# A change to a kernel

A Trainium2 kernel in Tile. Each change is traced through the code before it is run; then its result is given, and at the end why.

## The inputs

From the reference program:

~~~python
D_MODEL = 1024
BATCH = 1
SEQ = 256
DEPTH = 2
GRID_W = 64
CTX_LEN = 256
EPS = 1e-6
N_HEADS = 8
HEAD_DIM = 64
V_DIM = 2 * HEAD_DIM
QK_W = N_HEADS * 2 * HEAD_DIM
ATTN_W = N_HEADS * V_DIM
ROPE_HALF = HEAD_DIM // 2
ROPE_BASE = 10000.0
Q_BLOCK = 128
POOL_SIZES = (2, 4, 8, 16)
N_POOL_GROUPS = 4
POOL_W = D_MODEL
POOL_G = POOL_W // N_POOL_GROUPS
CONV_W = D_MODEL
CONV_K = 3
N_BRANCH = 3
N_MOD = 6
N_KEYS = 128
N_EXPERTS = N_KEYS * N_KEYS
PEER_HEADS = 8
PEER_TOPK = 16
PEER_QDIM = 256
PEER_HALF = PEER_QDIM // 2
PEER_CHUNK = 128
Q_OFF = 0
K_OFF = Q_OFF + QK_W
V_OFF = K_OFF + QK_W
POOL_OFF = V_OFF + ATTN_W
CIN_OFF = POOL_OFF + POOL_W
CB_OFF = CIN_OFF + CONV_W
CC_OFF = CB_OFF + CONV_W
GATE_OFF = CC_OFF + CONV_W
IN_W = GATE_OFF + N_BRANCH * D_MODEL
PLE_DIM = 256
MIX_WIDTH = D_MODEL
RET_HEAD_DIM = 128
RET_HEADS = (MIX_WIDTH // 2) // RET_HEAD_DIM
RET_WIDTH = RET_HEADS * RET_HEAD_DIM
MOBA_HEAD_DIM = 128
MOBA_WIDTH = MOBA_HEADS * MOBA_HEAD_DIM
def setup_inputs(seed=0):
    out = dict(first_inputs(seed))
    for name, value in second_inputs(seed + 1).items():
        if name != "x":
            out[name + "_2"] = value
    return out
def setup_inputs(seed=0):
    import zlib
    import numpy as np
    out = dict(_drawn_inputs(seed))
    spreads = {}
    factors = {'q_norm_g': 5.734,
     'k_norm_g': 5.631,
     'lam_vecs': 2.861,
     'attn_norm_g': 4.069,
     'pool_scale': 3.441,
     'norm_g_2': 2.954,
     'ret_norm_g_2': 6.261,
     'q_norm_g_2': 8.0,
     'k_norm_g_2': 8.0,
     'ple_norm_g_2': 15.82}
    for name, (base, spread) in spreads.items():
        noise = np.random.default_rng([zlib.crc32(name.encode()), seed]).standard_normal(out[name].shape)
        drawn = base * np.exp(spread * noise) if base else spread * noise
        out[name] = __import__('jax').numpy.asarray(drawn.astype(out[name].dtype))
    for name, factor in factors.items():
        out[name] = (out[name] * factor).astype(out[name].dtype)
    return out
~~~

## The kernel

This version passes the check below. Parts that the changes do not touch are left out, as marked.

~~~python
# ... lines 1 to 5 stand in the diff
from concourse import mybir
from concourse.masks import make_identity
F32 = mybir.dt.float32
F32R = mybir.dt.float32r
F16 = mybir.dt.float16
I32 = mybir.dt.int32
U32 = mybir.dt.uint32
AF = mybir.ActivationFunctionType
ALU = mybir.AluOpType
AX = mybir.AxisListType
PSUM = bass.MemoryType.PSUM
DRAM = bass.MemoryType.DRAM
P = 128
D = 1024
KD = 8
# ... lines 21 to 23 left out
NH = 8
POOL_SIZES = (2, 4, 8, 16)
TOPK = 16
SPANS = [TOPK // (a + 1) for a in range(TOPK)]
NCAND = sum(SPANS)
GSTAGE = 32
# ... lines 30 to 45 left out
def _layout(a):
# ... lines 47 to 62 left out
    o["cols"] = np.concatenate(cols, axis=1)
# ... lines 64 to 66 left out
    rows = np.concatenate(rows)
    o["rows"] = np.broadcast_to(rows, (P, rows.size))
    o["lam"] = np.broadcast_to(a["lam_vecs"].reshape(-1), (P, DEPTH * 256))
    for l in range(DEPTH):
        rows = np.concatenate([a["q_norm_g_2"][l], a["k_norm_g_2"][l]])
        o[f"rows2{l}"] = np.broadcast_to(rows, (P, 256))
    for l in range(DEPTH):
        w = a["w_in"][l]
        s = [w[:, i * D:(i + 1) * D] for i in range(10)]
        q, k, v, pool, cin, cb, cv, g0, g1, g2 = s
        ch = lambda m: _chunks(m)
# ... lines 78 to 84 stand in the diff
            _pairs(conv), _pairs(co), wide, pw, _pairs(mix), _pairs(ch(a["w_out"][l])),
            _pairs(ch(a["peer_wq"][l]))], axis=0)
        o[f"keys{l}"] = a["peer_keys"][l].transpose(3, 0, 1, 2).reshape(P, 16 * P)
        u = a["peer_u"][l].reshape(P, P, KD, P).transpose(1, 3, 2, 0).reshape(P, P, 1024)
        o[f"u{l}"] = _pairs(u)
        o[f"v{l}"] = _pairs(a["peer_v"][l].reshape(P, P, 1024).transpose(1, 0, 2))
        w = a["w_in_2"][l]
        s = [w[:, i * 512:(i + 1) * 512] for i in range(8)]
        rq, rk, rv, rz, mq, mk, mv, mz = s
        wide = np.concatenate([_wide(m) for m in (mq, mk, mv, rq, rk, rv)], axis=0)
        zs = np.concatenate([ch(mz), ch(rz)], axis=0)
        wp = _chunks(a["w_ple_2"][l]).transpose(1, 0, 2).reshape(1, P, 2048)
        o[f"wb{l}"] = np.concatenate([
            wp, wide, _pairs(zs), _pairs(ch(a["w_out_2"][l])), _pairs(ch(a["w_ple_gate_2"][l]))], axis=0)
        o[f"p{l}"] = a["p_2"][l, 0].T.reshape(2, P, 256).transpose(1, 0, 2)
    i = np.arange(256)
    inv = (10000.0 ** (-np.arange(16, dtype=f) / 16)).astype(f)
    ang = np.concatenate([(i // 64).astype(f)[:, None] * inv, (i % 64).astype(f)[:, None] * inv], axis=1)
    r1 = np.stack([np.cos(ang), np.sin(ang)], axis=1).astype(f)
    o["rope1"] = r1.reshape(2, P, 64).transpose(1, 0, 2)
    inv = (10000.0 ** (-np.arange(64, dtype=f) / 64)).astype(f)
    ang = i.astype(f)[:, None] * inv
    r2 = np.stack([np.cos(ang), np.sin(ang)], axis=1).astype(f)
    o["rope2"] = r2.reshape(2, P, 128).transpose(1, 0, 2)
    ic = np.zeros((4, 256), f)
    for g, wn in enumerate(POOL_SIZES):
        lo = wn // 2
        ic[g] = 1.0 / (np.clip(i + wn - lo, 0, 256) - np.clip(i - lo, 0, 256))
    o["invcnt"] = np.broadcast_to(ic, (P, 4, 256))
    lg = np.log1p(-np.power(2.0, -5.0 - np.arange(4)))
    rel = np.arange(256)[None, :] - np.arange(P)[:, None]
    dec = np.where(rel >= 0, np.exp(lg[:, None, None] * np.maximum(rel, 0)), 0.0) * P ** -0.5
    o["decay"] = dec.transpose(1, 0, 2).astype(f)
    dist = np.maximum(i[:, None] - i[None, :], 0)
    nf = np.maximum(dist, 1).astype(f)
    large = 16 + (np.log(nf / f(16)).astype(f) / f(math.log(2048 / 16)) * f(16)).astype(np.int32)
    bucket = np.where(dist < 16, dist, np.minimum(large, 31))
    o["bias"] = a["rel_bias_2"][bucket].reshape(2, P, 256, 4).transpose(1, 3, 0, 2)
# ... lines 123 to 128 stand in the diff
        self.dbg = dbg or {}
    def dumpqkv(self, l, h, Q, KT, V):
        nt = Q.shape[1]
        self.dump(f"Q{l}_{h}", Q)
        self.dump(f"K{l}_{h}", KT)
        self.dump(f"V{l}_{h}", V)
    def dump(self, name, ap):
# ... lines 136 to 151 left out
    def units(self, arr, first, count):
        for n in range(count):
            yield from self.wload(arr[first + n])
# ... lines 155 to 161 left out
    def chunk_mm(self, unit, xh, xl, t0, t1, nk=KD, koff=0):
        ps = self.pm.tile([P, 512], F32, tag="mm", name="ps_mm")
        wh, wl = unit
        o = ps[:, :t1 - t0]
        self.mm3(o, [(wh[:, k * P:(k + 1) * P], wl[:, k * P:(k + 1) * P],
                      xh[:, koff + k, t0:t1], xl[:, koff + k, t0:t1]) for k in range(nk)])
        return o
    def split(self, hi, lo, src, dve=False):
        nc = self.nc
        if dve:
            nc.vector.tensor_copy(hi, src)
        else:
            nc.scalar.activation(hi, src, AF.Copy)
        nc.vector.tensor_tensor(lo, src, hi.bitcast(F32), op=ALU.subtract)
# ... lines 176 to 179 left out
            sq = self.sp.tile([P, 512], F32, tag="t2k", name="sq")
            nc.scalar.activation(sq[:, :t], h[:, k, :t], AF.Square)
            nc.tensor.matmul(ps[:, :t], self.ones, sq[:, :t], start=(k == 0), stop=(k == KD - 1))
        ms = self.sp.tile([P, 512], F32, tag="t2k", name="ms")
        y = self.sp.tile([P, 512], F32, tag="t2k", name="y")
        z = self.sp.tile([P, 512], F32, tag="t2k", name="z")
# ... lines 186 to 197 left out
        xh = self.xp.tile([P, KD, 512], F32R, tag="xh", name="xh")
        xl = self.xp.tile([P, KD, 512], F32R, tag="xl", name="xl")
        for k in range(KD):
            n1 = self.sp.tile([P, 512], F32, tag="t2k", name="n1")
# ... lines 202 to 210 left out
    def small_rstd(self, out, ss, n, k):
        nc = self.nc
        nc.gpsimd.tensor_scalar(out, ss, 1.0 / n, EPS, op0=ALU.mult, op1=ALU.add)
        nc.gpsimd.tensor_tensor(out, out, self.mhalf[:, :k], op=ALU.pow)
    def consts(self, tmp):
# ... lines 216 to 225 left out
        self.ident = cp.tile([P, P], F32, name="ident", tag="ident")
# ... lines 227 to 252 left out
        nc.scalar.activation(self.sc, cc, AF.Tanh, scale=0.5)
# ... lines 254 to 257 left out
        self.half = {}
        for l in range(DEPTH):
            hc = cp.tile([P, 24], F32, name=f"hconv{l}", tag=f"hconv{l}")
            nc.vector.tensor_scalar(hc, self.col["conv", l], 0.5, None, op0=ALU.mult)
            self.half["conv", l] = hc
            hp = cp.tile([P, 8], F32, name=f"hpsc{l}", tag=f"hpsc{l}")
            nc.vector.tensor_scalar(hp, self.col["psc", l], 0.5, None, op0=ALU.mult)
# ... lines 265 to 267 left out
            nc.vector.tensor_scalar(ha, self.col["ang", l], 0.5 * (1.0 - lam_init), None, op0=ALU.mult)
# ... lines 269 to 282 left out
            lam = cp.tile([P, 1], F32, name=f"lam{l}", tag=f"lam{l}")
            nc.vector.tensor_scalar(lam, dots[:, 0:1], dots[:, 1:2], lam_init, op0=ALU.subtract, op1=ALU.add)
            self.half["lam", l] = lam
            for nm in ("q", "k"):
# ... lines 287 to 295 left out
                self.half["rc" + nm, l], self.half["rs" + nm, l] = c_, s_
    def modulation(self, l, ms):
        nc, g = self.nc, self.g
        for m in ms:
            ps = []
            for i in range(2):
                p_ = self.pm.tile([P, 512], F32, tag="mm", name="ps_mod")
                for kq in range(2):
                    raw = self.wp.tile([P, 2048], F32, tag="wraw", name="wraw_m", bufs=self.nraw)
                    nc.sync.dma_start(raw, g["wmod"][l, (m * 2 + i) * 2 + kq])
                    for q in range(4):
# ... lines 307 to 312 stand in the diff
                nc.scalar.activation(sb, ps[i], AF.Copy)
                for j in range(4):
                    nc.tensor.matmul(pp[:, i * 4 + j, :], sb[:, j * P:(j + 1) * P], self.sel, start=True, stop=True)
            b = self.col["bmod", l][:, m * 8:(m + 1) * 8]
            nc.vector.tensor_tensor(self.mod[:, l, m], pp, b[:, :, None].to_broadcast([P, KD, 2]), op=ALU.add)
            if m in (1, 4):
# ... lines 319 to 339 stand in the diff
            nc.vector.tensor_tensor(u[:, :ns, 1:257], v3(cs[:, :T]), v3(pin), op=ALU.mult)
            y = self.sp.tile([P, 512], F32, tag="t2k", name="yc")
            yv = v3(y[:, :T])
            nc.vector.tensor_scalar(yv, u[:, :ns, 0:256], tap[:, c:c + 1], None, op0=ALU.mult)
            for i in (1, 2):
                nc.vector.scalar_tensor_tensor(yv, u[:, :ns, i:i + 256], tap[:, i * 8 + c:i * 8 + c + 1], yv,
# ... lines 346 to 352 stand in the diff
        for c in range(8):
# ... lines 354 to 361 stand in the diff
            ps = self.pm.tile([P, 512], F32, tag="mm", name="ps_wide")
            terms = []
            for k in range(KD):
                wh, wl = parts[k // 2]
                s = slice((k % 2) * 512, (k % 2 + 1) * 512)
                terms.append((xh[:, k, tt * P:(tt + 1) * P], xl[:, k, tt * P:(tt + 1) * P], wh[:, s], wl[:, s]))
            self.mm3(ps, terms)
            yield tt, ps
    def qk_head(self, l, nm, ps, t2):
        nc = self.nc
        sq = self.sp.tile([P, 512], F32, tag="t2k", name="qsq")
        nc.scalar.activation(sq, ps, AF.Square)
        ss = self.tp.tile([P, 8], F32, tag="s8", name="qss")
        nc.vector.tensor_reduce(ss, sq.rearrange("p (a b) -> p a b", b=64), axis=AX.X, op=ALU.add)
        rs = self.tp.tile([P, 8], F32, tag="s8", name="qrs")
        self.small_rstd(rs, ss, 64, 8)
        xr = self.sp.tile([P, 512], F32, tag="t2k", name="qxr")
        v3 = lambda ap: ap.rearrange("p (a b) -> p a b", b=64)
        v4 = lambda ap: ap.rearrange("p (t a b) -> p t a b", t=2, b=64)
        nc.vector.tensor_tensor(v3(xr), v3(ps), rs[:, :, None].to_broadcast([P, 8, 64]), op=ALU.mult)
        if t2 >= 1:
            gr = self.row[nm + "g", l]
            nc.gpsimd.tensor_tensor(v3(xr), v3(xr), gr[:, None, :].to_broadcast([P, 8, 64]), op=ALU.mult)
            return xr
        o = self.sp.tile([P, 512], F32, tag="t2k", name="qo")
        tm = self.sp.tile([P, 512], F32, tag="t2k", name="qtm")
        c_, s_ = self.half["rc" + nm, l], self.half["rs" + nm, l]
        nc.gpsimd.tensor_tensor(v4(o), v4(xr), c_[:, :, None, :].to_broadcast([P, 2, 4, 64]), op=ALU.mult)
        for a in range(2):
            nc.vector.tensor_tensor(v4(tm)[:, :, :, 32 * a:32 * a + 32], v4(xr)[:, :, :, 32 - 32 * a:64 - 32 * a],
                                    s_[:, :, None, 32 * a:32 * a + 32].to_broadcast([P, 2, 4, 32]), op=ALU.mult)
        nc.vector.tensor_tensor(o, o, tm, op=ALU.add)
        return o
    def narrow_mm(self, piece, xh, xl, t2):
        ps = self.pm.tile([P, 512], F32, tag="mm", name="ps_nar")
        for j in range(2):
            t = slice((2 * t2 + j) * P, (2 * t2 + j + 1) * P)
            terms = []
            for k in range(KD):
                wh, wl = piece[k // 4]
                s = slice((k % 4) * 256, (k % 4 + 1) * 256)
# ... lines 403 to 414 stand in the diff
            pt = self.pt.tile([P, 4, P], F32, tag="tr", name="ps_kt")
            for j in range(4):
# ... lines 417 to 479 stand in the diff
        qts = list(range(T // P))
        w = g[f"wa{l}"]
        v3 = lambda ap: ap.rearrange("p (s t) -> p s t", s=ns)
        merged = self.mp.tile([P, KD, T], F32, tag="merged", name="merged")
        with ExitStack() as cx:
            E = cx.enter_context
            outer = self.mp
            self.mp = E(tc.tile_pool(name=f"att{l}", bufs=1, reuse_waits="tile"))
            self.pa = E(tc.tile_pool(name=f"pa{l}", bufs=2, space=PSUM, reuse_waits="tile"))
            self.pt = E(tc.tile_pool(name=f"pt{l}", bufs=2, space=PSUM, reuse_waits="tile"))
            self.po = E(tc.tile_pool(name=f"po{l}", bufs=1, space=PSUM, reuse_waits="tile"))
            self.qpad = [self.mp.tile([P, 2, T], F32, tag=f"qpad{i}", name=f"qpad{i}") for i in range(2)]
            for i in range(2):
# ... lines 493 to 564 stand in the diff
            mp = c.enter_context(self.tc.tile_pool(name=f"mp4{l}", bufs=1, reuse_waits="tile"))
            mh = mp.tile([P, KD, T], F32R, tag="mh", name="mh")
            ml = mp.tile([P, KD, T], F32R, tag="ml", name="ml")
            for k in range(KD):
                self.split(mh[:, k, :T], ml[:, k, :T], merged[:, k, :T])
            it = self.units(w, 45, 4)
            for c_ in range(KD):
                ps = self.chunk_mm(next(it), mh, ml, 0, T)
                self.residual(l, 2, c_, hT, ps, T)
        self.dump(f"h{l}m", hT)
    def residual(self, l, m, c, hT, ps, T):
        for s in range(T // 256):
            t = slice(s * 256, (s + 1) * 256)
            self.nc.vector.scalar_tensor_tensor(hT[:, c, t], ps[:, t], self.mod[:, l, m, c, s:s + 1], hT[:, c, t],
                                                op0=ALU.mult, op1=ALU.add)
    def peer(self, l, hT, T):
        nc, g, tc = self.nc, self.g, self.tc
        nq = T // GSTAGE
        segs = [(s * 256, (s + 1) * 256) for s in range(T // 256)]
        xh, xl = self.norm_split(hT, T, lambda k, s: self.mod[:, l, 4, k, s:s + 1], lambda k, s: self.mod[:, l, 3, k, s:s + 1], segs)
        nlead = NLEAD[l]
        gd = self.dp.tile([nq, P, P, GSTAGE], F32, tag=f"gd{l}", name=f"gd{l}")
        hd = self.dp.tile([nlead, P, 2, T], F32, tag=f"hd{l}", name=f"hd{l}")
        with ExitStack() as cx:
            E = cx.enter_context
            self.hsp = E(tc.tile_pool(name=f"hs{l}", bufs=2, reuse_waits="tile"))
            with ExitStack() as c:
                gp = c.enter_context(tc.tile_pool(name=f"picks{l}", bufs=1, reuse_waits="tile"))
                self.pa = c.enter_context(tc.tile_pool(name=f"psc{l}", bufs=2, space=PSUM, reuse_waits="tile"))
                self.pt = c.enter_context(tc.tile_pool(name=f"pg{l}", bufs=3, space=PSUM, reuse_waits="tile"))
                eT = gp.tile([P, T], F32, tag="eT", name="eT")
                gT = gp.tile([P, T], F32, tag="gT", name="gT")
# ... lines 597 to 603 stand in the diff
                self.pv = c.enter_context(tc.tile_pool(name=f"pv{l}", bufs=1, space=PSUM, reuse_waits="tile"))
                lead = [[2 * i, 2 * i + 1] for i in range(nlead // 2)]
                rest = [[2 * i, 2 * i + 1] for i in range(nlead // 2, 32)]
                jobs = []
                while lead or rest:
                    for src in (rest, lead):
                        if src:
                            jobs += src.pop(0)
                keep = None
                if T == 256:
                    zero = self.sp.tile([P, 512], F32R, tag="t2k", name="zero")
                    nc.vector.tensor_scalar(zero, self.ident[:, None, :].to_broadcast([P, 4, P]), 0.0, None, op0=ALU.mult)
                    keep = [self.pv.tile([P, 512], F32, tag=f"keep{i}", name=f"keep{i}") for i in range(4)]
                    for i in range(4):
                        nc.tensor.matmul(keep[i], zero[:, :P], zero, start=True, stop=False, skip_group_check=True)
                cur = self.prep(l, jobs[0], xh, xl, T, gd, hd)
                for n in range(64):
                    nxt = self.prep(l, jobs[n + 1], xh, xl, T, gd, hd) if n < 63 else None
                    self.values(l, cur, hT, T, keep, n == 63)
                    cur = nxt
# ... lines 624 to 627 left out
    def prep(self, l, b, xh, xl, T, gd, hd):
        nc = self.nc
        G = self.gates(l, b, gd, T // GSTAGE, T)
        if b >= NLEAD[l]:
            hs = self.hidden(l, b, xh, xl, T)
        else:
            hs = self.hsp.tile([P, 2, T], F32, tag="hs", name="hs_r", bufs=2)
# ... lines 635 to 649 left out
                ps = self.pv.tile([P, 512], F32, tag="pv", name="ps_v", bufs=5)
# ... lines 651 to 659 left out
    def select(self, l, xh, xl, T, eT, gT):
        nc, g = self.nc, self.g
        nt = T // P
        with self.tc.tile_pool(name=f"select{l}", bufs=1, reuse_waits="tile") as kp:
# ... lines 664 to 667 left out
            it = self.units(g[f"wa{l}"], 49, 8)
            for hi in range(16):
                ps = self.chunk_mm(next(it), xh, xl, 0, T)
                qt = self.sp.tile([P, 512], F32, tag="t2k", name="qt")
                nc.scalar.activation(qt[:, :T], ps, AF.Copy)
                pss = self.pa.tile([P, 4, P], F32, tag="at", name="ps_sc")
                for tt in range(nt):
                    nc.tensor.matmul(pss[:, tt, :], qt[:, tt * P:(tt + 1) * P], keys[:, hi, :], start=True, stop=True)
                sc = self.sp.tile([P, 4, P], F32, tag="t2k", name="sc_sb")
# ... lines 677 to 687 left out
    def expand(self, l, xh, xl, T, eT, gT, gd, hd):
        nc = self.nc
        nq = T // GSTAGE
        nlead = NLEAD[l]
        with self.tc.tile_pool(name=f"expand{l}", bufs=1, reuse_waits="tile") as kp:
            ei = self.sp.tile([P, 512], I32, tag="t2k", name="ei")
            nc.vector.tensor_copy(ei[:, :T], eT[:, :T])
            ej = self.sp.tile([P, 512], I32, tag="t2k", name="ej")
# ... lines 696 to 721 left out
                        pg = self.pt.tile([P, 4, P], F32, tag="tr", name="ps_g")
# ... lines 723 to 745 left out
        hs = self.hsp.tile([P, 2, T], F32, tag="hs", name="hs", bufs=2)
        it = self.units(self.g[f"u{l}"], b, 1)
# ... lines 748 to 779 left out
        junk = kp.tile([P, NCAND], F32, tag="jk", name="jk", bufs=2)
# ... lines 781 to 789 left out
        sm = kp.tile([P, 8], F32, tag="gsm", name="gsm")
        nc.vector.tensor_reduce(sm, ts, axis=AX.X, op=ALU.add)
        nc.vector.reciprocal(sm, sm)
        nc.vector.tensor_tensor(ts, ts, sm[:, :, None].to_broadcast([P, 8, 16]), op=ALU.mult)
        pt = self.pt.tile([P, 2, P], F32, tag="tr", name="ps_rt")
# ... lines 795 to 798 left out
    def second(self, l, hT):
        nc, g, tc = self.nc, self.g, self.tc
        T = 256
        w = g[f"wb{l}"]
        with ExitStack() as c:
            mp = c.enter_context(tc.tile_pool(name=f"sb{l}", bufs=1, reuse_waits="tile"))
            self.pa = c.enter_context(tc.tile_pool(name=f"pa_s{l}", bufs=2, space=PSUM, reuse_waits="tile"))
            self.pt = c.enter_context(tc.tile_pool(name=f"pt_s{l}", bufs=2, space=PSUM, reuse_waits="tile"))
            self.po = c.enter_context(tc.tile_pool(name=f"po_s{l}", bufs=1, space=PSUM, reuse_waits="tile"))
            pt_ = self.sp.tile([P, 2, T], F32, tag="t2k", name="pT")
# ... lines 809 to 829 left out
            bias = mp.tile([P, 4, 2, 256], F32, tag="bias", name="bias")
            nc.scalar.dma_start(bias, g["bias"])
            mask = self.sp.tile([P, 2, 256], F32, tag="t2k", name="mask")
# ... lines 833 to 850 left out
                        o = self.sp.tile([P, 512], F32, tag="t2k", name="o2")
# ... lines 852 to 854 left out
                            junk = self.sp.tile([P, 512], F32, tag="t2k", name="junk2")
# ... lines 856 to 862 left out
                            tm = self.sp.tile([P, 512], F32, tag="t2k", name="tm2")
# ... lines 864 to 874 left out
                        pt = self.pt.tile([P, 4, P], F32, tag="tr", name="ps_t2")
# ... lines 876 to 882 left out
            for h in range(4):
                po = self.po.tile([P, 512], F32, tag="ot", name="ps_o2")
                for tt in range(2):
                    nk = (tt + 1) * P
                    ps = self.pa.tile([P, 512], F32, tag="at", name="ps_s2")
                    nc.tensor.matmul(ps[:, :256], qT["m"][:, h, tt * P:(tt + 1) * P], kT["m"][:, h, :], start=True, stop=True)
                    s = self.sp.tile([P, 512], F32, tag="t2k", name="s2")
                    nc.vector.scalar_tensor_tensor(s[:, :256], ps[:, :256], scale, bias[:, h, tt, :], op0=ALU.mult, op1=ALU.add)
                    mx = self.tp.tile([P, 2], F32, tag="s2", name="mx2")
# ... lines 892 to 894 left out
                    pt = self.pt.tile([P, 4, P], F32, tag="tr", name="ps_at2")
                    for j in range(tt + 1):
                        nc.tensor.transpose(pt[:, j, :], s[:, j * P:(j + 1) * P], self.ident)
                    aT = self.sp.tile([P, 4, P], F32, tag="t2k", name="aT2")
                    nc.scalar.activation(aT[:, :tt + 1, :], pt[:, :tt + 1, :], AF.Copy)
                    pv = self.pt.tile([P, P], F32, tag="tr", name="ps_pv2")
                    for j in range(tt + 1):
                        nc.tensor.matmul(pv, aT[:, j, :], val["m"][:, j, h * P:(h + 1) * P], start=(j == 0), stop=(j == tt))
                    on = self.tp.tile([P, P], F32, tag="s128", name="on2", bufs=3)
# ... lines 904 to 907 left out
                m = self.sp.tile([P, 512], F32, tag="t2k", name="mm2")
                nc.vector.scalar_tensor_tensor(m[:, :T], z, 0.5, po[:, :T], op0=ALU.mult, op1=ALU.mult)
                self.split(mh[:, 4 + h, :], ml[:, 4 + h, :], m[:, :T])
            for h in range(4):
                ps = self.pa.tile([P, 512], F32, tag="at", name="ps_r")
                sT = self.sp.tile([P, 512], F32, tag="t2k", name="sT")
                nc.tensor.matmul(ps[:, 0:256], kT["r"][:, h, 0:128], qT["r"][:, h, 0:256], start=True, stop=True)
                nc.vector.tensor_tensor(sT[:, 0:256], ps[:, 0:256], decay[:, h, :], op=ALU.mult)
                ps = self.pa.tile([P, 512], F32, tag="at", name="ps_r1")
                nc.tensor.matmul(ps[:, 0:128], kT["r"][:, h, 128:256], qT["r"][:, h, 128:256], start=True, stop=True)
                nc.vector.tensor_tensor(sT[:, 256:384], ps[:, 0:128], decay[:, h, 0:128], op=ALU.mult)
                po = self.po.tile([P, 512], F32, tag="ot", name="ps_o3")
                for tt in range(2):
                    pv = self.pt.tile([P, P], F32, tag="tr", name="ps_pv3")
# ... lines 922 to 926 left out
                    mv = self.tp.tile([P, 2], F32, tag="s2", name="bmv")
                    nc.vector.bn_aggr(mv, st)
                    self.small_rstd(mv[:, 1:2], mv[:, 1:2], 1, 1)
                    on = self.tp.tile([P, P], F32, tag="s128", name="on3", bufs=3)
# ... lines 931 to 934 left out
                m = self.sp.tile([P, 512], F32, tag="t2k", name="mr2")
                nc.vector.scalar_tensor_tensor(m[:, :T], z, self.half["rng", l][:, h:h + 1], po[:, :T], op0=ALU.mult, op1=ALU.mult)
                self.split(mh[:, h, :], ml[:, h, :], m[:, :T])
            it = self.units(w, 17, 4)
# ... lines 939 to 943 left out
            it = self.units(w, 21, 4)
            for k in range(KD):
                ps = self.chunk_mm(next(it), xh, xl, 0, T)
                th = self.sp.tile([P, 512], F32, tag="t2k", name="thg")
# ... lines 948 to 951 left out
    def silu2(self, pz, T):
        nc = self.nc
        z = self.sp.tile([P, 512], F32, tag="t2k", name="z2")
        nc.scalar.activation(z[:, :T], pz, AF.Tanh, scale=0.5)
        nc.vector.scalar_tensor_tensor(z[:, :T], z[:, :T], 1.0, pz, op0=ALU.add, op1=ALU.mult)
        return z[:, :T]
    def run(self, stages=99):
        nc, tc, g = self.nc, self.tc, self.g
        with ExitStack() as ctx:
            E = ctx.enter_context
            self.cp = E(tc.tile_pool(name="consts", bufs=1))
            with tc.tile_pool(name="setup", bufs=1, reuse_waits="tile") as tmp:
                self.consts(tmp)
            self.wp = E(tc.tile_pool(name="weights", bufs=2))
            self.xp = E(tc.tile_pool(name="xn", bufs=1))
            self.sp = E(tc.tile_pool(name="work", bufs=6))
            self.tp = E(tc.tile_pool(name="tiny", bufs=6))
            self.dp = E(tc.tile_pool(name="dram", bufs=1, space=DRAM))
# ... lines 970 to 976 stand in the diff
            for l in range(DEPTH):
                if stages <= l * 2:
                    break
                T = 512 if l == 0 else 256
                scale = lambda k, s: self.mod[:, l, 1, k, s:s + 1]
                shift = lambda k, s: self.mod[:, l, 0, k, s:s + 1]
                if l == 0:
                    with tc.tile_pool(name="first", bufs=1, reuse_waits="tile") as fp:
                        h0 = fp.tile([P, KD, 512], F32, tag="h0", name="h0")
                        nc.sync.dma_start(h0, g["hx"])
                        xh, xl = self.norm_split(h0, 512, scale, shift, segs)
                else:
                    xh, xl = self.norm_split(hT, 512, scale, shift, segs)
                with tc.tile_pool(name=f"mix{l}", bufs=1, reuse_waits="tile") as self.mp:
                    merged = self.mixer(l, xh, xl, T)
                    if l == 0:
                        hp = E(tc.tile_pool(name="resid", bufs=1, side="right"))
                        hT = hp.tile([P, KD, 512], F32, tag="hT", name="hT")
# ... lines 995 to 1021 left out
~~~

## The check

Each version is built for the chip and then run in the instruction-level simulator with its race detector on. The run must end, and the outputs must be finite and agree with the reference within bounds. A version can fail by a data race, a semaphore race, a deadlock, NaN or inf, wrong values, a read of memory that it has not written, or a refusal by the build. The simulator fills memory that was never written with NaN and refuses most reads of bytes that still belong to an earlier tile. Tile gives a tile its slot at its first write; tiles of one tag take their slots in the order in which the code first writes them, while other ready work may be reordered; a deadlock over slots is found when the kernel is built.

## Change 1, to the kernel above

~~~diff
--- before.py
+++ after.py
@@ -1,5 +1,6 @@
 import math
 from contextlib import ExitStack
+from itertools import chain, islice
 import numpy as np
 import concourse.bass as bass
 import concourse.tile as tile
@@ -78,7 +79,7 @@
         conv = np.stack([ch(cin), ch(cb), ch(cv)], axis=1).reshape(24, P, 1024)
         wide = np.stack([_narrow(k), _narrow(q), _narrow(v)], axis=1).reshape(12, P, 2048)
         co = np.stack([ch(g2), ch(a["conv_out_w"][l])], axis=1).reshape(16, P, 1024)
-        mix = np.stack([ch(g0), ch(g1), ch(pool)], axis=1).reshape(24, P, 1024)
+        mix = np.concatenate([np.stack([ch(g1), ch(pool)], axis=1).reshape(16, P, 1024), ch(g0)], axis=0)
         pw = np.stack([_chunks(a["pool_w"][l, g]) for g in range(4)], axis=0).reshape(8, P, 256)
         pw = pw.transpose(1, 0, 2).reshape(1, P, 2048)
         o[f"wa{l}"] = np.concatenate([
@@ -123,6 +124,19 @@
     mask = np.where(i[:, None] >= i[None, :], 0.0, -1e30).astype(f)
     o["mask"] = mask.reshape(2, P, 256).transpose(1, 0, 2)
     return {k: np.ascontiguousarray(v, dtype=f) for k, v in o.items()}
+def weaver(main, n, fill, m):
+    done = 0
+    main, fill = iter(main), iter(fill)
+    for i, _ in enumerate(main):
+        yield
+        while done * n < (i + 1) * m and next(fill, fill) is not fill:
+            done += 1
+            yield
+    for _ in fill:
+        yield
+def weave(main, n, fill, m):
+    for _ in weaver(main, n, fill, m):
+        pass
 class Prog:
     def __init__(self, nc, tc, g, dbg=None):
         self.nc, self.tc, self.g = nc, tc, g
@@ -307,6 +321,8 @@
                         nc.tensor.matmul(p_[32 * q:32 * q + 32, :], self.sc[:, kq * 4 + q, :], raw[:, q * 512:(q + 1) * 512],
                                          start=(kq == 0), stop=(kq == 1), tile_position=(0, 32 * q))
                 ps.append(p_)
+                if i == 0:
+                    yield
             pp = self.pm.tile([P, KD, 2], F32, tag="mm", name="ps_modt")
             for i in range(2):
                 sb = self.sp.tile([P, 512], F32, tag="t2k", name="modsb")
@@ -319,21 +335,22 @@
                 gn = self.col["n1" if m == 1 else "n2", l]
                 nc.vector.tensor_scalar(self.mod[:, l, m], self.mod[:, l, m], 1.0, None, op0=ALU.add)
                 nc.vector.tensor_tensor(self.mod[:, l, m], self.mod[:, l, m], gn[:, :, None].to_broadcast([P, KD, 2]), op=ALU.mult)
-    def conv(self, l, xh, xl, T):
+            yield
+    def conv(self, l, xh, xl, yh, yl, mp, T):
         nc, g = self.nc, self.g
         ns = T // 256
         w = g[f"wa{l}"]
-        yh = self.mp.tile([P, KD, T], F32R, tag="yh", name="yh")
-        yl = self.mp.tile([P, KD, T], F32R, tag="yl", name="yl")
         tap = self.half["conv", l]
         it = self.units(w, 0, 12)
         for c in range(8):
             pin = self.chunk_mm(next(it), xh, xl, 0, T)
+            yield
             pb = self.chunk_mm(next(it), xh, xl, 0, T)
+            yield
             pc = self.chunk_mm(next(it), xh, xl, 0, T)
             cs = self.sp.tile([P, 512], F32, tag="t2k", name="cs")
             nc.scalar.activation(cs[:, :T], pc, AF.Copy)
-            u = self.mp.tile([P, ns, 258], F32, tag="upad", name="upad", bufs=2)
+            u = mp.tile([P, ns, 258], F32, tag="upad", name="upad", bufs=2)
             nc.gpsimd.memset(u[:, :ns, 0:1], 0.0)
             nc.gpsimd.memset(u[:, :ns, 257:258], 0.0)
             v3 = lambda ap: ap.rearrange("p (s t) -> p s t", s=ns)
@@ -346,7 +363,7 @@
                                                op0=ALU.mult, op1=ALU.add)
             nc.vector.tensor_tensor(y[:, :T], y[:, :T], pb, op=ALU.mult)
             self.split(yh[:, c, :T], yl[:, c, :T], y[:, :T])
-        return yh, yl
+            yield
     def conv_out(self, l, xh, xl, yh, yl, merged, T):
         nc = self.nc
         it = self.units(self.g[f"wa{l}"], 12, 8)
@@ -354,8 +371,10 @@
             pg = self.chunk_mm(next(it), xh, xl, 0, T)
             th = self.sp.tile([P, 512], F32, tag="t2k", name="th2")
             nc.scalar.activation(th[:, :T], pg, AF.Tanh, scale=0.5)
+            yield
             po = self.chunk_mm(next(it), yh, yl, 0, T)
             nc.vector.scalar_tensor_tensor(merged[:, c, :T], th[:, :T], 1.0, po, op0=ALU.add, op1=ALU.mult)
+            yield
     def wide_mm(self, w, first, xh, xl, tts):
         parts = self.wload(w[first]) + self.wload(w[first + 1])
         for tt in tts:
@@ -403,12 +422,13 @@
                 terms.append((xh[:, k, t], xl[:, k, t], wh[:, s], wl[:, s]))
             self.mm3(ps[:, j * 256:(j + 1) * 256], terms)
         return ps
-    def qkv(self, l, hp, xh, xl, T):
+    def qkv(self, l, hp, xh, xl, T, out):
         nc = self.nc
         w = self.g[f"wa{l}"]
         KT = self.mp.tile([P, 2, 512], F32, tag="KT", name="KT", bufs=2)
         Q = self.mp.tile([P, T // P, 256], F32, tag="Q", name="Q", bufs=2)
         V = self.mp.tile([P, 4, 256], F32, tag="V", name="V", bufs=2)
+        out[hp] = (Q, KT, V)
         pk = self.wload(w[20 + 3 * hp])
         for t2 in range(2):
             o = self.qk_head(l, "k", self.narrow_mm(pk, xh, xl, t2), t2)
@@ -417,63 +437,74 @@
                 nc.tensor.transpose(pt[:, j, :], o[:, j * P:(j + 1) * P], self.ident)
             nc.scalar.activation(KT[:, :, t2 * 256:(t2 + 1) * 256].rearrange("p h (t k) -> p t h k", t=2),
                                  pt.rearrange("p (t h) k -> p t h k", t=2), AF.Copy)
+            yield
         pk = self.wload(w[21 + 3 * hp])
         for t2 in range(T // 256):
             o = self.qk_head(l, "q", self.narrow_mm(pk, xh, xl, t2), t2)
             nc.scalar.activation(Q[:, 2 * t2:2 * t2 + 2, :].rearrange("p a b -> p (a b)"), o, AF.Copy)
+            yield
         pk = self.wload(w[22 + 3 * hp])
         for t2 in range(2):
             ps = self.narrow_mm(pk, xh, xl, t2)
             nc.scalar.activation(V[:, 2 * t2:2 * t2 + 2, :].rearrange("p a b -> p (a b)"), ps, AF.Copy)
-        return Q, KT, V
-    def attention(self, l, h, Q, KT, V, qts):
+            yield
+        self.dumpqkv(l, 2 * hp, Q, KT, V)
+    def attention(self, l, heads, qkvs, qts, aoT):
         nc = self.nc
         nt = len(qts)
         scale = 64 ** -0.5
-        pq = self.pt.tile([P, 4, P], F32, tag="tr", name="ps_qt")
-        for tt in qts:
-            nc.tensor.transpose(pq[:, tt, :], Q[:, tt, (h % 2) * P:(h % 2 + 1) * P], self.ident)
-        qp = self.qpad[h % 2]
-        nc.scalar.activation(qp[0:64, 0, :nt * P], pq[0:64, :nt, :].rearrange("p a b -> p (a b)"), AF.Copy)
-        nc.scalar.activation(qp[64:128, 1, :nt * P], pq[64:128, :nt, :].rearrange("p a b -> p (a b)"), AF.Copy)
-        po = self.po.tile([P, 512], F32, tag="ot", name="ps_ot")
         lam = self.half["lam", l]
-        for tt in qts:
-            k0 = 0 if tt < 2 else 256
-            nk = 512 - k0
-            ss = [self.pa.tile([P, 512], F32, tag="at", name=f"ps_s{i}") for i in range(2)]
-            mx = self.tp.tile([P, 2], F32, tag="s2", name="mx")
-            sm = self.tp.tile([P, 2], F32, tag="s2", name="sm")
-            e = []
-            for i in range(2):
-                nc.tensor.matmul(ss[i][:, :nk], qp[:, i, tt * P:(tt + 1) * P], KT[:, h % 2, k0:512], start=True, stop=True)
-                nc.vector.tensor_reduce(mx[:, i:i + 1], ss[i][:, :nk], axis=AX.X, op=ALU.max, negate=True)
-            nc.vector.tensor_scalar(mx, mx, scale, None, op0=ALU.mult)
-            for i in range(2):
-                ei = self.sp.tile([P, 512], F32, tag="t2k", name="ei")
-                nc.scalar.activation(ei[:, :nk], ss[i][:, :nk], AF.Exp, bias=mx[:, i:i + 1], scale=scale, accum_out=sm[:, i:i + 1])
-                e.append(ei)
-            nc.vector.reciprocal(sm, sm)
-            nc.vector.tensor_tensor(sm[:, 1:2], sm[:, 1:2], lam, op=ALU.mult)
-            nc.vector.tensor_scalar(e[1][:, :nk], e[1][:, :nk], sm[:, 1:2], None, op0=ALU.mult)
-            nc.vector.scalar_tensor_tensor(e[0][:, :nk], e[0][:, :nk], sm[:, 0:1], e[1][:, :nk], op0=ALU.mult, op1=ALU.subtract)
-            pt = self.pt.tile([P, 4, P], F32, tag="tr", name="ps_at")
-            n4 = nk // P
-            for j in range(n4):
-                nc.tensor.transpose(pt[:, j, :], e[0][:, j * P:(j + 1) * P], self.ident)
-            aT = self.sp.tile([P, 4, P], F32, tag="t2k", name="aT")
-            nc.scalar.activation(aT[:, :n4, :], pt[:, :n4, :], AF.Copy)
-            pv = self.pt.tile([P, P], F32, tag="tr", name="ps_pv")
-            for j in range(n4):
-                nc.tensor.matmul(pv, aT[:, j, :], V[:, k0 // P + j, (h % 2) * P:(h % 2 + 1) * P], start=(j == 0), stop=(j == n4 - 1))
-            junk = self.tp.tile([P, P], F32, tag="s128", name="junk", bufs=3)
-            s1 = self.tp.tile([P, 1], F32, tag="s2", name="os")
-            nc.scalar.activation(junk, pv, AF.Square, accum_out=s1)
-            self.small_rstd(s1, s1, 128, 1)
-            on = self.tp.tile([P, P], F32, tag="s128", name="on", bufs=3)
-            nc.vector.tensor_scalar(on, pv, s1, None, op0=ALU.mult)
-            nc.tensor.transpose(po[:, tt * P:(tt + 1) * P], on, self.ident)
-        return po
+        for h in heads:
+            Q, KT, V = qkvs[h // 2]
+            hs = slice((h % 2) * P, (h % 2 + 1) * P)
+            pq = self.pt.tile([P, 4, P], F32, tag="tr", name="ps_qt")
+            for tt in qts:
+                nc.tensor.transpose(pq[:, tt, :], Q[:, tt, hs], self.ident)
+            qp = self.qpad[h % 2]
+            nc.scalar.activation(qp[0:64, 0, :nt * P], pq[0:64, :nt, :].rearrange("p a b -> p (a b)"), AF.Copy)
+            nc.scalar.activation(qp[64:128, 1, :nt * P], pq[64:128, :nt, :].rearrange("p a b -> p (a b)"), AF.Copy)
+            yield
+            po = self.po.tile([P, 512], F32, tag="ot", name="ps_ot")
+            for tt in qts:
+                k0 = 0 if tt < 2 else 256
+                nk = 512 - k0
+                n4 = nk // P
+                ss = [self.pa.tile([P, 512], F32, tag="at", name=f"ps_s{i}") for i in range(2)]
+                mx = self.tp.tile([P, 2], F32, tag="s2", name="mx")
+                sm = self.tp.tile([P, 2], F32, tag="s2", name="sm")
+                e = []
+                for i in range(2):
+                    nc.tensor.matmul(ss[i][:, :nk], qp[:, i, tt * P:(tt + 1) * P], KT[:, h % 2, k0:512], start=True, stop=True)
+                    nc.vector.tensor_reduce(mx[:, i:i + 1], ss[i][:, :nk], axis=AX.X, op=ALU.max, negate=True)
+                nc.vector.tensor_scalar(mx, mx, scale, None, op0=ALU.mult)
+                for i in range(2):
+                    ei = self.sp.tile([P, 512], F32, tag="t2k", name="ei")
+                    nc.scalar.activation(ei[:, :nk], ss[i][:, :nk], AF.Exp, bias=mx[:, i:i + 1], scale=scale, accum_out=sm[:, i:i + 1])
+                    e.append(ei)
+                nc.vector.reciprocal(sm, sm)
+                nc.vector.tensor_tensor(sm[:, 1:2], sm[:, 1:2], lam, op=ALU.mult)
+                nc.vector.tensor_scalar(e[1][:, :nk], e[1][:, :nk], sm[:, 1:2], None, op0=ALU.mult)
+                nc.vector.scalar_tensor_tensor(e[0][:, :nk], e[0][:, :nk], sm[:, 0:1], e[1][:, :nk], op0=ALU.mult, op1=ALU.subtract)
+                yield
+                pt = self.pt.tile([P, 4, P], F32, tag="tr", name="ps_at")
+                for j in range(n4):
+                    nc.tensor.transpose(pt[:, j, :], e[0][:, j * P:(j + 1) * P], self.ident)
+                aT = self.sp.tile([P, 4, P], F32, tag="t2k", name="aT")
+                nc.scalar.activation(aT[:, :n4, :], pt[:, :n4, :], AF.Copy)
+                yield
+                pv = self.pt.tile([P, P], F32, tag="tr", name="ps_pv")
+                for j in range(n4):
+                    nc.tensor.matmul(pv, aT[:, j, :], V[:, k0 // P + j, hs], start=(j == 0), stop=(j == n4 - 1))
+                junk = self.tp.tile([P, P], F32, tag="s128", name="junk", bufs=3)
+                s1 = self.tp.tile([P, 1], F32, tag="s2", name="os")
+                nc.scalar.activation(junk, pv, AF.Square, accum_out=s1)
+                self.small_rstd(s1, s1, 128, 1)
+                on = self.tp.tile([P, P], F32, tag="s128", name="on", bufs=3)
+                nc.vector.tensor_scalar(on, pv, s1, None, op0=ALU.mult)
+                yield
+                nc.tensor.transpose(po[:, tt * P:(tt + 1) * P], on, self.ident)
+            nc.scalar.activation(aoT[:, h, :], po[:, :nt * P], AF.Copy, scale=self.half["ang", l])
+            self.done.add(h)
     def mixer(self, l, xh, xl, T):
         nc, g, tc = self.nc, self.g, self.tc
         ns = T // 256
@@ -493,72 +524,97 @@
                 nc.gpsimd.memset(self.qpad[i][64:128, 0, :], 0.0)
                 nc.gpsimd.memset(self.qpad[i][0:64, 1, :], 0.0)
             aoT = self.mp.tile([P, NH, T], F32, tag="aoT", name="aoT")
-            for h in range(NH):
-                if h % 2 == 0:
-                    Q, KT, V = self.qkv(l, h // 2, xh, xl, T)
-                    self.dumpqkv(l, h, Q, KT, V)
-                po = self.attention(l, h, Q, KT, V, qts)
-                nc.scalar.activation(aoT[:, h, :], po[:, :T], AF.Copy, scale=self.half["ang", l])
-            att = self.mp
-            with tc.tile_pool(name=f"conv{l}", bufs=1, reuse_waits="tile") as self.mp:
-                yh, yl = self.conv(l, xh, xl, T)
-                self.conv_out(l, xh, xl, yh, yl, merged, T)
+            qkvs, self.done = {}, set()
+            steps = 1 + 3 * len(qts)
+            for _ in self.qkv(l, 0, xh, xl, T, qkvs):
+                pass
+            with tc.tile_pool(name=f"conv{l}", bufs=1, reuse_waits="tile") as mp:
+                yh = mp.tile([P, KD, T], F32R, tag="yh", name="yh")
+                yl = mp.tile([P, KD, T], F32R, tag="yl", name="yl")
+                conv = self.conv(l, xh, xl, yh, yl, mp, T)
+                fill = chain(islice(conv, 6), self.qkv(l, 1, xh, xl, T, qkvs), islice(conv, 12),
+                             self.qkv(l, 2, xh, xl, T, qkvs), conv, self.conv_out(l, xh, xl, yh, yl, merged, T))
+                nq = 4 + T // 256
+                weave(self.attention(l, range(5), qkvs, qts, aoT), 5 * steps, fill, 24 + 16 + 2 * nq)
             self.dump(f"conv{l}", merged)
-            if l == 0:
-                self.modulation(0, range(2, 6))
-            with tc.tile_pool(name=f"pool{l}", bufs=1, reuse_waits="tile") as self.mp:
-                it = self.units(w, 33, 12)
-                for h in range(NH):
-                    gi = h // 2
-                    pg = self.chunk_mm(next(it), xh, xl, 0, T)
-                    th0 = self.sp.tile([P, 512], F32, tag="t2k", name="th0")
-                    nc.scalar.activation(th0[:, :T], pg, AF.Tanh, scale=0.5)
-                    nc.vector.scalar_tensor_tensor(th0[:, :T], th0[:, :T], 1.0, aoT[:, h, :], op0=ALU.add, op1=ALU.mult)
-                    nc.gpsimd.tensor_tensor(merged[:, h, :T], merged[:, h, :T], th0[:, :T], op=ALU.add)
-                    pg = self.chunk_mm(next(it), xh, xl, 0, T)
-                    th1 = self.mp.tile([P, T], F32, tag="th", name="th1", bufs=3)
-                    nc.scalar.activation(th1, pg, AF.Tanh, scale=0.5)
-                    pu = self.chunk_mm(next(it), xh, xl, 0, T)
-                    if h % 2 == 0:
-                        ph = self.mp.tile([P, 2, T], F32R, tag="plh", name="plh", bufs=1)
-                        pl = self.mp.tile([P, 2, T], F32R, tag="pll", name="pll", bufs=1)
-                        invcnt = self.mp.tile([P, 256], F32, tag="invcnt", name="invcnt")
-                        nc.sync.dma_start(invcnt, g["invcnt"][:, gi, :])
-                        thp = th1
-                    u = self.mp.tile([P, ns, 272], F32, tag="pu", name="pu", bufs=1)
-                    nc.gpsimd.memset(u[:, :, 0:8], 0.0)
-                    nc.gpsimd.memset(u[:, :, 264:272], 0.0)
-                    nc.scalar.activation(u[:, :, 8:264], v3(pu), AF.Copy)
-                    cur, n, step = u, 272, 1
-                    for r in range(gi + 1):
-                        n -= step
-                        nx = self.mp.tile([P, ns, 272], F32, tag=f"pw{r % 2}", name=f"pw{r % 2}", bufs=1)
-                        nc.gpsimd.tensor_tensor(nx[:, :, :n], cur[:, :, :n], cur[:, :, step:step + n], op=ALU.add)
-                        cur, step = nx, step * 2
-                    o0 = 8 - POOL_SIZES[gi] // 2
-                    pool = self.sp.tile([P, 512], F32, tag="t2k", name="pooled")
-                    nc.gpsimd.tensor_tensor(v3(pool[:, :T]), cur[:, :, o0:o0 + 256],
-                                            invcnt[:, None, :].to_broadcast([P, ns, 256]), op=ALU.mult)
-                    nc.vector.tensor_tensor(v3(pool[:, :T]), v3(pool[:, :T]), u[:, :, 8:264], op=ALU.subtract)
-                    self.split(ph[:, h % 2, :T], pl[:, h % 2, :T], pool[:, :T])
-                    if h % 2 == 1:
-                        pwr = self.sp.tile([P, 512], F32, tag="t2k", name="pwr")
-                        nc.sync.dma_start(pwr, w[32][:, gi * 512:(gi + 1) * 512])
-                        pwh = self.sp.tile([P, 512], F32R, tag="t2k", name="pwh")
-                        pwl = self.sp.tile([P, 512], F32R, tag="t2k", name="pwl")
-                        self.split(pwh, pwl, pwr)
-                        for j in range(2):
-                            c = 2 * gi + j
-                            s = slice(j * 256, (j + 1) * 256)
-                            py = self.chunk_mm((pwh[:, s], pwl[:, s]), ph, pl, 0, T, nk=2)
-                            th = thp if j == 0 else th1
-                            nc.vector.tensor_scalar(th, th, 1.0, self.half["psc", l][:, c:c + 1], op0=ALU.add, op1=ALU.mult)
-                            tm = self.sp.tile([P, 512], F32, tag="t2k", name="ptm")
-                            nc.vector.tensor_tensor(tm[:, :T], th, py, op=ALU.mult)
-                            nc.gpsimd.tensor_tensor(merged[:, c, :T], merged[:, c, :T], tm[:, :T], op=ALU.add)
+            with tc.tile_pool(name=f"pool{l}", bufs=1, reuse_waits="tile") as mp:
+                mix = self.gate_pool(l, xh, xl, aoT, merged, mp, T)
+                mods = self.modulation(0, range(2, 6)) if l == 0 else iter(())
+                fill = chain(self.qkv(l, 3, xh, xl, T, qkvs), weaver(mods, 8, mix, 24))
+                weave(self.attention(l, range(5, 8), qkvs, qts, aoT), 3 * steps, fill, 20 + nq + (6 if l == 0 else 0))
             self.mp = outer
         self.dump(f"merged{l}", merged)
         return merged
+    def gate_pool(self, l, xh, xl, aoT, merged, mp, T):
+        nc, g = self.nc, self.g
+        ns = T // 256
+        w = g[f"wa{l}"]
+        v3 = lambda ap: ap.rearrange("p (s t) -> p s t", s=ns)
+        it = self.units(w, 33, 12)
+        late = None
+        for h in range(NH):
+            gi = h // 2
+            pg = self.chunk_mm(next(it), xh, xl, 0, T)
+            if late:
+                self.pool_out(l, late, merged, mp, T)
+                late = None
+            th1 = mp.tile([P, T], F32, tag="th", name="th1", bufs=3)
+            nc.scalar.activation(th1, pg, AF.Tanh, scale=0.5)
+            yield
+            pu = self.chunk_mm(next(it), xh, xl, 0, T)
+            if h % 2 == 0:
+                ph = mp.tile([P, 2, T], F32R, tag="plh", name="plh", bufs=1)
+                pl = mp.tile([P, 2, T], F32R, tag="pll", name="pll", bufs=1)
+                invcnt = mp.tile([P, 256], F32, tag="invcnt", name="invcnt")
+                nc.sync.dma_start(invcnt, g["invcnt"][:, gi, :])
+                thp = th1
+            u = mp.tile([P, ns, 272], F32, tag="pu", name="pu", bufs=1)
+            nc.gpsimd.memset(u[:, :, 0:8], 0.0)
+            nc.gpsimd.memset(u[:, :, 264:272], 0.0)
+            nc.scalar.activation(u[:, :, 8:264], v3(pu), AF.Copy)
+            cur, n, step = u, 272, 1
+            for r in range(gi + 1):
+                n -= step
+                nx = mp.tile([P, ns, 272], F32, tag=f"pw{r % 2}", name=f"pw{r % 2}", bufs=1)
+                nc.gpsimd.tensor_tensor(nx[:, :, :n], cur[:, :, :n], cur[:, :, step:step + n], op=ALU.add)
+                cur, step = nx, step * 2
+            o0 = 8 - POOL_SIZES[gi] // 2
+            pool = self.sp.tile([P, 512], F32, tag="t2k", name="pooled")
+            nc.gpsimd.tensor_tensor(v3(pool[:, :T]), cur[:, :, o0:o0 + 256],
+                                    invcnt[:, None, :].to_broadcast([P, ns, 256]), op=ALU.mult)
+            nc.vector.tensor_tensor(v3(pool[:, :T]), v3(pool[:, :T]), u[:, :, 8:264], op=ALU.subtract)
+            self.split(ph[:, h % 2, :T], pl[:, h % 2, :T], pool[:, :T])
+            yield
+            if h % 2 == 1:
+                late = (gi, ph, pl, thp, th1)
+        for h in range(NH):
+            pg = self.chunk_mm(next(it), xh, xl, 0, T)
+            if late:
+                self.pool_out(l, late, merged, mp, T)
+                late = None
+            assert h in self.done
+            th0 = self.sp.tile([P, 512], F32, tag="t2k", name="th0")
+            nc.scalar.activation(th0[:, :T], pg, AF.Tanh, scale=0.5)
+            nc.vector.scalar_tensor_tensor(th0[:, :T], th0[:, :T], 1.0, aoT[:, h, :], op0=ALU.add, op1=ALU.mult)
+            nc.gpsimd.tensor_tensor(merged[:, h, :T], merged[:, h, :T], th0[:, :T], op=ALU.add)
+            yield
+    def pool_out(self, l, late, merged, mp, T):
+        nc = self.nc
+        w = self.g[f"wa{l}"]
+        gi, ph, pl, th0, th1 = late
+        pwr = self.sp.tile([P, 512], F32, tag="t2k", name="pwr")
+        nc.sync.dma_start(pwr, w[32][:, gi * 512:(gi + 1) * 512])
+        pwh = self.sp.tile([P, 512], F32R, tag="t2k", name="pwh")
+        pwl = self.sp.tile([P, 512], F32R, tag="t2k", name="pwl")
+        self.split(pwh, pwl, pwr)
+        for j, th in enumerate((th0, th1)):
+            c = 2 * gi + j
+            s = slice(j * 256, (j + 1) * 256)
+            py = self.chunk_mm((pwh[:, s], pwl[:, s]), ph, pl, 0, T, nk=2)
+            nc.vector.tensor_scalar(th, th, 1.0, self.half["psc", l][:, c:c + 1], op0=ALU.add, op1=ALU.mult)
+            tm = self.sp.tile([P, 512], F32, tag="t2k", name="ptm")
+            nc.vector.tensor_tensor(tm[:, :T], th, py, op=ALU.mult)
+            nc.gpsimd.tensor_tensor(merged[:, c, :T], merged[:, c, :T], tm[:, :T], op=ALU.add)
     def mixer_out(self, l, merged, hT, T):
         nc, w = self.nc, self.g[f"wa{l}"]
         with ExitStack() as c:
@@ -597,7 +653,8 @@
                 self.select(l, xh, xl, T, eT, gT)
                 self.expand(l, xh, xl, T, eT, gT, gd, hd)
                 if l == 0:
-                    self.modulation(1, range(6))
+                    for _ in self.modulation(1, range(6)):
+                        pass
             with ExitStack() as c:
                 self.pp = c.enter_context(tc.tile_pool(name=f"peerv{l}", bufs=1, reuse_waits="tile"))
                 self.wq["v"] = c.enter_context(tc.tile_pool(name=f"wv{l}", bufs=1, reuse_waits="tile"))
@@ -970,7 +1027,8 @@
             self.pm = E(tc.tile_pool(name="pm", bufs=3, space=PSUM))
             self.wq = {"u": self.wp}
             self.nraw, self.nunit = 2, {"u": 4, "v": 5}
-            self.modulation(0, range(2))
+            for _ in self.modulation(0, range(2)):
+                pass
             self.dump("mod0", self.mod[:, 0, 0:2])
             hT = None
             segs = [(0, 256), (256, 512)]
~~~

### Trace

1. Hunks in order.
   - The import line and the helpers `weaver` and `weave`: Python only.
   - `_layout`: rows of `mix` become g1/pool pairs for 8 chunks, then 8 chunks of g0.
   - `modulation`: becomes a generator and yields with `ps_mod` (tag `mm`) live.
   - `conv`: takes `yh`, `yl`, `mp` and yields 3 times per chunk. `conv_out` yields twice per chunk.
   - `qkv`: records its tiles in `out[hp]` and yields `4 + T//256` times.
   - `attention`: covers a list of heads, yields, and writes `aoT` and `self.done`.
   - `mixer`: two weaves. `gate_pool` and `pool_out` replace the inline loop.
   - `peer` and `run`: exhaust the modulation generator.

2. Does the weight order still match the reader? The old stack was (8,3,P,1024), read as g0, g1, pool per `h`. The new one is (8,2,P,1024) reshaped to 16, then 8 of g0, so 24 chunks and 12 paired rows as before. `gate_pool` takes `it = self.units(w, 33, 12)`: two units per `h` in loop one (g1 then pool), one per `h` in loop two (g0). First trip: unit 0 is g1 chunk 0, unit 1 pool chunk 0. Last of loop one: units 14 and 15. Loop two starts at unit 16, g0 chunk 0, and ends at 23. They match.

3. Yield counts against constants. `conv`: 3 × 8 = 24. `conv_out`: 2 × 8 = 16. `qkv`: 2 + T/256 + 2 = `nq`, 6 at l=0 and 5 at l=1. `attention`: 1 + 3 per query tile, so `steps` is 13 or 7. `modulation(0, range(2, 6))`: 2 × 4 = 8. `gate_pool`: 16 + 8 = 24. After main call i, `done` is ceil((i+1)·m/n).

4. Can a head read Q, KT or V before its `qkv` has been emitted? First weave, l=0: n=65, m=52. Head 2 begins in call i=26, before which ceil(26·52/65)=21 fill items have run; `qkv(1)` ends at item 12. Head 4 begins at i=52, after 42 items; `qkv(2)` ends at item 30. At l=1, n=35 and m=50: head 2 at i=14 has 20 items against 11, and head 4 at i=28 has 40 against 28. `qkv(0)` is exhausted before the weave. Second weave, l=0: n=39, m=32; head 6 at i=13 has 11 against 6. At l=1, n=21, m=25; head 6 at i=7 has 9 against 5. Every read follows its writes in trace order, so dependencies are recorded.

5. Do the two slots of KT, Q and V jam? `qkv(2)` needs the slot of `qkv(0)`, read by heads 0 and 1. At l=0 it follows 24 items: 24·65 < (i+1)·52 first holds at i=30, after head 1's last code in call 26. At l=1 it follows 23 items: 23·35 < (i+1)·50 first at i=16, after call 14. `qkv(3)` takes the slot of `qkv(1)`, whose heads 2 and 3 ended in the first weave. No slot waits on code traced later.

6. Do interleaved streams hold weight units against each other? `islice(conv, 6)` stops after two whole chunks: 6 units, 3 rows of two. `islice(conv, 12)` stops after 12 more. So no half-used row remains when `qkv` loads `pk`. `qkv(3)` ends before `mix` begins, and `modulation` holds `wraw` only within one step. The body of `wload` is left out; the printed streams are sequential in any case.

7. PSUM pressure. Tag `mm` has 3 slots. In `conv`, `pin`, `pb` and `pc` stay live over yields, but attention allocates only `tr`, `at` and `ot`, and the chain runs no other `mm` user before the chunk ends. In `gate_pool` beside modulation, `ps_mod` 0 stays live over three mix steps. The worst step has `ps_mod`, `pg` (not yet read when `pool_out` runs), `py` 0 and then `py` 1: a fourth request. Does it wedge? `py` 0 is released by `nc.vector.tensor_tensor(tm[:, :T], th, py, op=ALU.mult)`, which needs `th` (already written) and a `t2k` slot, and depends on neither `pg` nor `ps_mod`. Slots come from a free pool, so `py` 1 takes that one. Later `ps_mod` 0, `ps_mod` 1 and `ps_modt` need at most three, with no mix tile held: `pg` and `pu` are each read before their yield. The accumulation in `ps_mod` is closed by `stop=(kq == 1)` before the yield, and two live tiles do not share a bank. The pool sum is unchanged: 3+2+2+1 = 8 banks.

8. Tag `tr` (2): `pq`, `ps_at`, `pv` and `ps_kt` are all read before their step's yield. Tag `ot` (1): head h's `po` is read by the copy to `aoT` before head h+1 writes its own. Tag `at` (2): both `ss` are consumed in the first step of a tile.

9. Tag `t2k` (6). Across yields attention holds one tile: `e[0]`, then `aT`. `pool_out` adds `pwr`, `pwh`, `pwl`, `tm`, `tm`: six in all, and `pwr` and the first `tm` free themselves. `qk_head` adds sq, xr, o, tm: five. `conv_out` holds `th` over a yield while attention needs `e[0]`, `e[1]`, `aT`: four. Even a `conv_out` or `pool_out` request that waited for `e[0]` would wait on transposes needing only a `tr` slot, which can proceed. Tag `s128` (3): only `on` crosses a yield, and junk and the next `on` fit.

10. Is `th` overwritten before the deferred `pool_out`? Three slots: at h=2, h=0 and h=1 are live; `pool_out` is traced first, then the third slot is taken. At h=3 the slot of h=0 is free. `ph` and `pl` (bufs=1) for group 1 are allocated after group 0's `pool_out`. Group 3 is drained at the first trip of loop two. No stale use.

11. Does `assert h in self.done` fire at build? At l=0, mix item 16 (h=0) is weaver index 4·5+1+1=22, fill index 28. Items up to 31 run inside the attention loop, reaching h=2, and heads 0 to 4 were added in the first weave. The rest runs after main ends and adds head 7. At l=1 the empty `mods` gives plain order: 25−5=20 mix items, reaching h=3. The assertion holds.

12. Pools: the conv and pool pools are passed as `mp`, while `self.mp` stays the att pool for `qkv`. All att tags were first created by `qkv(0)`, `qpad` and `aoT` before the conv pool opens. Nesting and tags are as before, so no growth. Each weave drains its fill before its `with` closes, so no generator touches a closed pool.

13. Arithmetic: `merged` is first fully written by `conv_out` in weave one. Pool terms and gated attention terms are then added, now pool first; only rounding order changes. `aoT` keeps its scale, and `th0` the +1. The Trainium skill's ban on GpSimd touching PSUM holds: new gpsimd operands are `merged`, `tm`, `u` and `pool`, all SBUF. The VectorE ops with `pb`, `po` or `py` have one PSUM tensor each.

14. Modulation rows 2 to 5 are complete when the second weave drains, before `residual` and `peer` use them. The other two calls are exhausted by loops; the printed text shows no bare call left.

15. Weighing: no step ended in a fault. The riskiest new access is the fourth `mm` tile with `ps_mod` and `pg` live, closed by the `tm` multiply that frees `py` 0. Next is head 2's read of `qkvs[1]`, closed by 21 ≥ 12. Residual doubt lies in the unseen `wload` and slot scheduling. The forecast is a pass.

Verdict before the run: it passes the check (chance of passing: 88 in 100).

### Result

The version passed the check.

## Why change 1 passed

A near version read memory that it had not written, or went out of bounds:

~~~text
RuntimeError: Attempt to read data for sbuf tensor aoT_20071 (id: 2254) accessed memory that's potentially conflicting with
  - G_19700 (line 791, 
~~~

From that version to this one (the hunks that bear on the fault; one other is left out):

~~~diff
--- before.py
+++ after.py
@@ -505,4 +505,5 @@
                 nc.tensor.transpose(po[:, tt * P:(tt + 1) * P], on, self.ident)
             nc.scalar.activation(aoT[:, h, :], po[:, :nt * P], AF.Copy, scale=self.half["ang", l])
+            self.done.add(h)
     def mixer(self, l, xh, xl, T):
         nc, g, tc = self.nc, self.g, self.tc
@@ -524,5 +525,5 @@
                 nc.gpsimd.memset(self.qpad[i][0:64, 1, :], 0.0)
             aoT = self.mp.tile([P, NH, T], F32, tag="aoT", name="aoT")
-            qkvs = {}
+            qkvs, self.done = {}, set()
             steps = 1 + 3 * len(qts)
             for _ in self.qkv(l, 0, xh, xl, T, qkvs):
@@ -541,5 +542,5 @@
                 mods = self.modulation(0, range(2, 6)) if l == 0 else iter(())
                 fill = chain(self.qkv(l, 3, xh, xl, T, qkvs), weaver(mods, 8, mix, 24))
-                weave(self.attention(l, range(5, 8), qkvs, qts, aoT), 3 * steps, fill, (24 + 8 + nq) * 0.85)
+                weave(self.attention(l, range(5, 8), qkvs, qts, aoT), 3 * steps, fill, 20 + nq + (6 if l == 0 else 0))
             self.mp = outer
         self.dump(f"merged{l}", merged)
@@ -554,10 +555,4 @@
         for h in range(NH):
             gi = h // 2
-            pg = self.chunk_mm(next(it), xh, xl, 0, T)
-            th0 = self.sp.tile([P, 512], F32, tag="t2k", name="th0")
-            nc.scalar.activation(th0[:, :T], pg, AF.Tanh, scale=0.5)
-            nc.vector.scalar_tensor_tensor(th0[:, :T], th0[:, :T], 1.0, aoT[:, h, :], op0=ALU.add, op1=ALU.mult)
-            nc.gpsimd.tensor_tensor(merged[:, h, :T], merged[:, h, :T], th0[:, :T], op=ALU.add)
-            yield
             pg = self.chunk_mm(next(it), xh, xl, 0, T)
             if late:
@@ -593,5 +588,15 @@
             if h % 2 == 1:
                 late = (gi, ph, pl, thp, th1)
-        self.pool_out(l, late, merged, mp, T)
+        for h in range(NH):
+            pg = self.chunk_mm(next(it), xh, xl, 0, T)
+            if late:
+                self.pool_out(l, late, merged, mp, T)
+                late = None
+            assert h in self.done
+            th0 = self.sp.tile([P, 512], F32, tag="t2k", name="th0")
+            nc.scalar.activation(th0[:, :T], pg, AF.Tanh, scale=0.5)
+            nc.vector.scalar_tensor_tensor(th0[:, :T], th0[:, :T], 1.0, aoT[:, h, :], op0=ALU.add, op1=ALU.mult)
+            nc.gpsimd.tensor_tensor(merged[:, h, :T], merged[:, h, :T], th0[:, :T], op=ALU.add)
+            yield
     def pool_out(self, l, late, merged, mp, T):
         nc = self.nc
~~~

The easiest place to break is the gate's read of `aoT[:, h, :]`, because the gate now runs as filler beside the attention that writes it. Tile tracks dependencies by the order in which the code emits accesses, so the write must be emitted first.

In the near version head h's gate stood first in trip h, with quota `(24 + 8 + nq) * 0.85`. At l=1 that is 37 × 0.85 = 31.45 against n = 21. Head 7's gate has fill index 5 + 21 = 26; 26 × 21 = 546 < (i+1) × 31.45 first holds at i=17. Head 7's copy to `aoT` is emitted only when main is exhausted, after i=20. So the read comes first. At l=0 head 7's gate comes after main ends. The message names `aoT` conflicting with `G_19700`, likely bytes left by layer 0's gates tile; it does not print the head.

Here the second `for h in range(NH):` loop holds the gates and the quota at l=1 is 25. Filler inside the attention reaches only h=3, and heads 0 to 4 were finished by the first weave. `assert h in self.done`, fed by `self.done.add(h)`, would stop a wrong emission order at build. The rule comes from the check's text and the code.

On a chip. No chip run of this version is shown, and a pass in the simulator leaves that open.

The trace in hindsight. The forecast was right, and step 11 decided it: at l=0 filler inside attention reaches h=2, at l=1 h=3, both below head 5, and the remainder follows head 7's copy. One detail of step 7 is false: `pc` is requested after the second yield of its chunk and read into `cs` before the third, so only `pin` and `pb` stay live over yields; the step's conclusion holds. Step 13's list of gpsimd operands is incomplete: `th0`, `invcnt` and the `pw` tiles are left out, and they too lie in SBUF.

Step 15 ranked the fourth `mm` tile and head 2's read of `qkvs[1]` as riskiest, while the near version broke on `aoT`, which step 11 had closed. Step 6 leaned on the left-out body of `wload`. The pass settles, for the simulator, the doubts over `wload` and the slots of `mm` and `t2k`.

To carry over. When a consumer becomes filler woven by a quota into its producer, compute for every layer the step at which each read is emitted and compare it with the step that emits the write, the last head included.
